# A change to a kernel

A Trainium2 kernel in raw Bass. Each change is traced through the code before it is run; then its result is given, and at the end why.

## The inputs

From the reference program:

~~~python
D_MODEL = 1024
BATCH = 1
SEQ = 1024
DEPTH = 1
DEC_BATCH = 1
DEC_SEQ = 64
PAST_LEN = 1024
CHUNK = 64
NORM_EPS = 1e-6
LOG_FLOOR = 1e-30
HG_HEADS = 4
HG_DK = 128
HG_DV = 128
HG_KW = HG_HEADS * HG_DK
HG_W = HG_HEADS * HG_DV
GLA_HEADS = 4
GLA_DK = 64
GLA_DV = 128
GLA_KW = GLA_HEADS * GLA_DK
GLA_W = GLA_HEADS * GLA_DV
GLA_GATE_RANK = 16
GLA_GATE_NORM = 16.0
IN_SPLITS = (HG_KW, HG_KW, HG_W, HG_W, GLA_KW, GLA_KW, GLA_W, GLA_W, GLA_GATE_RANK, D_MODEL, D_MODEL)
IN_COLS = sum(IN_SPLITS)
N_GROUPS = 4
EXPERTS_PER_GROUP = 8
N_EXPERTS = N_GROUPS * EXPERTS_PER_GROUP
TOPK_IN_GROUP = 2
D_EXPERT = 512
MOE_BLOCK = 128
kernel_name = 'hybrid_hgrn2_gla_hmoe_stream_step'
_drawn_inputs = setup_inputs
def setup_inputs(seed: int = 0) -> dict:
    key = jax.random.key(seed)
    ks = jax.random.split(key, 32)
    f32 = jnp.float32
    def nrm(k, shape, scale):
        return jax.random.normal(k, shape, f32) * scale
    D = D_MODEL
    return {
        'x_prompt': nrm(ks[0], (BATCH, SEQ, D), 1.0),
        'x_sample': nrm(ks[1], (DEC_BATCH, DEC_SEQ, D), 1.0),
        'c_prompt': nrm(ks[2], (BATCH, D), 1.0),
        'c_sample': nrm(ks[3], (DEC_BATCH, D), 1.0),
        'state_hgrn': nrm(ks[4], (DEPTH, DEC_BATCH, HG_HEADS, HG_DK, HG_DV), 0.5),
        'state_gla': nrm(ks[5], (DEPTH, DEC_BATCH, GLA_HEADS, GLA_DK, GLA_DV), 2.0),
        'w_ada': nrm(ks[6], (DEPTH, D, 6 * D), 0.5 * D ** -0.5),
        'b_ada': nrm(ks[7], (DEPTH, 6 * D), 0.02),
        'norm_mix': 1.0 + nrm(ks[8], (DEPTH, D), 0.02),
        'norm_ffn': 1.0 + nrm(ks[9], (DEPTH, D), 0.02),
        'w_in': nrm(ks[10], (DEPTH, D, IN_COLS), D ** -0.5),
        'hg_lb': nrm(ks[11], (DEPTH, HG_KW), 0.5),
        'hg_onorm': 1.0 + nrm(ks[12], (DEPTH, HG_DV), 0.02),
        'w_gk2': nrm(ks[13], (DEPTH, GLA_GATE_RANK, GLA_KW), GLA_GATE_RANK ** -0.5),
        'b_gk': nrm(ks[14], (DEPTH, GLA_KW), 0.1),
        'gla_onorm': 1.0 + nrm(ks[15], (DEPTH, GLA_DV), 0.02),
        'w_br_a': nrm(ks[16], (DEPTH, HG_W, D), HG_W ** -0.5),
        'w_br_b': nrm(ks[17], (DEPTH, GLA_W, D), GLA_W ** -0.5),
        'w_out': nrm(ks[18], (DEPTH, D, D), D ** -0.5),
        'w_rg': nrm(ks[19], (DEPTH, D, N_GROUPS), D ** -0.5),
        'b_rg': nrm(ks[20], (DEPTH, N_GROUPS), 0.01),
        'w_re': nrm(ks[21], (DEPTH, D, N_EXPERTS), D ** -0.5),
        'b_re': nrm(ks[22], (DEPTH, N_EXPERTS), 0.01),
        'w_e_gate': nrm(ks[23], (DEPTH, N_EXPERTS, D, D_EXPERT), D ** -0.5),
        'w_e_up': nrm(ks[24], (DEPTH, N_EXPERTS, D, D_EXPERT), D ** -0.5),
        'w_e_down': nrm(ks[25], (DEPTH, N_EXPERTS, D_EXPERT, D), D_EXPERT ** -0.5),
        'norm_final': 1.0 + nrm(ks[26], (D,), 0.02),
    }
def setup_inputs(seed=0):
    import zlib
    import numpy as np
    out = dict(_drawn_inputs(seed))
    spreads = {}
    factors = {'state_hgrn': 8.0,
     'norm_ffn': 5.388,
     'hg_onorm': 8.0,
     'gla_onorm': 8.0,
     'b_rg': 8.0,
     'b_re': 8.0,
     'norm_final': 2.776}
    for name, (base, spread) in spreads.items():
        noise = np.random.default_rng([zlib.crc32(name.encode()), seed]).standard_normal(out[name].shape)
        drawn = base * np.exp(spread * noise) if base else spread * noise
        out[name] = __import__('jax').numpy.asarray(drawn.astype(out[name].dtype))
    for name, factor in factors.items():
        out[name] = (out[name] * factor).astype(out[name].dtype)
    return out
~~~

## The kernel

This version passes the check below. Parts that the changes do not touch are left out, as marked.

~~~python
from contextlib import ExitStack
import numpy as np
import concourse.bass as bass
from concourse import mybir
F32 = mybir.dt.float32
F32R = mybir.dt.float32r
BF16 = mybir.dt.bfloat16
I32 = mybir.dt.int32
U32 = mybir.dt.uint32
ALU = mybir.AluOpType
ACT = mybir.ActivationFunctionType
AX = mybir.AxisListType
P = 128
D = 1024
KD = D // P
# ... lines 16 to 32 left out
def after(n):
    return n + START
def landed(n):
    return n * 16 + START
# ... lines 37 to 48 left out
    def sb(self, name, shape, dtype=F32):
        return self.ctx.enter_context(self.nc.sbuf_tensor(f"{self.name}_{name}", shape, dtype))
    def psum(self, name, shape, dtype=F32):
        return self.ctx.enter_context(self.nc.psum_tensor(f"{self.name}_psum_{name}", shape, dtype))
    def sem(self, name):
        s = self.nc.alloc_semaphore(f"{self.name}_{name}")
        self.sems.append(s)
        return s
# ... lines 57 to 70 left out
def split_matmul(nc, out, lhs, rhs, start, stop):
    nc.tensor.matmul(out, lhs[0], rhs[0], start=start, stop=False)
    nc.tensor.matmul(out, lhs[0], rhs[1], start=False, stop=False)
    return nc.tensor.matmul(out, lhs[1], rhs[0], start=False, stop=stop)
def condition(nc, a, mod_d, h_hi, h_lo, ident):
    AC = 512
    NA = 6 * D // AC
    FIRST = 2 * D // AC
    with Stage(nc, "c") as s:
# ... lines 80 to 98 left out
        p_x = s.psum("x", [P, 2, KD, P])
# ... lines 100 to 104 left out
        w_in = [s.sem(f"w_in{i}") for i in range(4)]
# ... lines 106 to 110 left out
        x_normed, x_turned, h_full, hi_done, lo_done = (
            s.sem("x_normed"), s.sem("x_turned"), s.sem("h_full"), s.sem("hi_done"), s.sem("lo_done"))
# ... lines 113 to 119 left out
        def _(sp):
# ... lines 121 to 124 left out
            for j in range(NA):
                if j >= 4:
                    sp.wait_ge(ada_done, after(j - 3))
                sp.dma_start(w[:, j % 4], w_ada[:, :, j * AC:(j + 1) * AC]).then_inc(w_in[j % 4], 16)
# ... lines 129 to 139 left out
        def _(pool):
# ... lines 141 to 146 left out
            for t in range(NT + 1):
                t0, n = TILES[t]
                pool.wait_ge(h_full, after(t + 1))
                nc.gpsimd.tensor_copy(h_hi[:, :, t0:t0 + n], hf[:, t % 2, :, 0:n]).then_inc(hi_done, 1)
        @block.scalar
        def _(act):
# ... lines 153 to 180 left out
            def modulate(t):
                t0, n = TILES[t]
                g = int(t == NT)
                act.wait_ge(x_turned, after(t + 1))
                if t >= 2:
                    act.wait_ge(lo_done, after(t - 1))
                    act.wait_ge(hi_done, after(t - 1))
                for k in range(KD):
                    m = nc.scalar.activation(hf[:, t % 2, k, 0:n], p_x[:, t % 2, k, 0:n], ACT.Identity,
# ... lines 190 to 199 left out
        def _(dve):
            dve.wait_ge(c_act, after(3))
            nc.vector.scalar_tensor_tensor(out=c_sig[:, :], in0=c_rows[:, :], scalar=0.0, in1=c_tmp[:, :],
                                           op0=ALU.min, op1=ALU.subtract).then_inc(c_dve, 1)
# ... lines 204 to 214 left out
            def scale_rows(t):
# ... lines 216 to 224 left out
                if t >= 2:
                    dve.wait_ge(x_turned, after(t - 1))
                nc.vector.tensor_scalar(xn[0:n, t % 2, :], x[0:n, t % 4, :], q[:, 5:6], None, ALU.mult).then_inc(x_normed, 1)
                nc.vector.tensor_scalar(q[:, 6:7], q[:, 5:6], 1.0, None, ALU.mult).then_inc(rstd_dve, 1)
            def low_half(t):
                t0, n = TILES[t]
                dve.wait_ge(hi_done, after(t + 1))
                nc.vector.tensor_tensor(h_lo[:, :, t0:t0 + n], hf[:, t % 2, :, 0:n],
                                        h_hi[:, :, t0:t0 + n].bitcast(F32), ALU.subtract).then_inc(lo_done, 1)
# ... lines 234 to 252 left out
        def _(pe):
# ... lines 254 to 260 left out
            def ada(j):
                pe.wait_ge(w_in[j % 4], landed(j // 4 + 1))
# ... lines 263 to 275 left out
            for t in range(NT + 1):
# ... lines 277 to 282 left out
                for k in range(KD):
                    m = nc.tensor.transpose(p_x[:, t % 2, k, 0:n], xn[0:n, t % 2, k * P:(k + 1) * P], ident[0:n, 0:n])
                m.then_inc(x_turned, 1)
def mix_heads(nc, a, kind, h_hi, h_lo, ident, mix_d, gate_d, state_out, consts):
# ... lines 287 to 308 left out
    with Stage(nc, kind) as s:
# ... lines 310 to 333 left out
        p_u = s.psum("u", [P, 512])
# ... lines 335 to 347 left out
        w_in = [s.sem(f"w_in{i}") for i in range(2)]
# ... lines 349 to 359 left out
        o_done, o_kept, u_done, state_ready = s.sem("o_done"), s.sem("o_kept"), s.sem("u_done"), s.sem("state_ready")
# ... lines 361 to 365 left out
        w_cols = a["w_in"].rearrange("l (k p) c -> p (l k) c", p=P)
# ... lines 367 to 375 left out
        def _(sp):
# ... lines 377 to 381 left out
            with sp.Fori(0, UNITS) as it:
                for n, (name, base, step) in enumerate(blocks):
# ... lines 384 to 386 left out
                    sp.dma_start(w[:, n % 2], w_cols[:, :, bass.ds(col, P)]).then_inc(w_in[n % 2], 16)
        @block.gpsimd
        def _(pool):
            if not HG:
# ... lines 391 to 393 left out
                nc.gpsimd.tensor_tensor(lr_lo[:, :, :], lr_w[:, :, :], lr_hi[:, :, :].bitcast(F32), ALU.subtract).then_inc(lr_split, 1)
            with pool.Fori(0, UNITS) as it:
                for n in range(NB):
                    pool.wait_ge(w_in[n % 2], landed(it * (NB // 2) + n // 2 + 1))
# ... lines 398 to 402 left out
                    nc.gpsimd.tensor_tensor(w_lo[:, n % 2], w[:, n % 2], w_hi[:, n % 2].bitcast(F32),
                                            ALU.subtract).then_inc(w_lo_done, 1)
        @block.tensor
        def _(pe):
            if not HG:
                pe.wait_ge(lr_split, after(2))
                for c, (c0, n) in enumerate(COLS):
                    if c:
                        pe.wait_ge(lr_kept, after(c))
                    for k_ in range(KD):
                        m = split_matmul(nc, p_ms[0:RANK, 0:n], (lr_hi[:, k_, :], lr_lo[:, k_, :]),
# ... lines 414 to 416 left out
            with pe.Fori(0, UNITS) as it:
# ... lines 418 to 423 left out
                def project(n_):
                    pe.wait_ge(w_lo_done, after(it * NB + n_ + 1))
                    for c, (c0, n) in enumerate(COLS):
                        e = (LG + n_) * NC + c
                        pe.wait_ge(proj_kept, after(it * PB * NC + max(e - 1, 0)))
                        for k_ in range(KD):
                            m = split_matmul(nc, p_proj[:, bank(e), 0:n], (w_hi[:, n_ % 2, k_, :], w_lo[:, n_ % 2, k_, :]),
# ... lines 431 to 457 left out
                def outputs(j):
# ... lines 459 to 478 left out
                    nc.tensor.matmul(p_u[ch, 0:DV], tok[0:n, i % 2, 0, ch], vt[0:n, :], start=True, stop=True).then_inc(u_done, 1)
# ... lines 480 to 501 left out
        def keep_output(act, it, j):
# ... lines 503 to 506 left out
            nc.scalar.activation(o[sub][:, t0:t0 + n], p_o[:, j % 2, 0:n], ACT.Copy).then_inc(o_kept, 1)
        @block.scalar
        def _(act):
            nc.scalar.preload_act_table_set("natural_log_exp_and_others")
            if not HG:
                for c, (c0, n) in enumerate(COLS):
                    act.wait_ge(lr_done, after(c + 1))
                    nc.scalar.activation(lr[:, c0:c0 + n], p_ms[0:RANK, 0:n], ACT.Copy).then_inc(lr_kept, 1)
            with act.Fori(0, UNITS) as it:
                def keep(pb, dst, func=ACT.Copy, **kw):
# ... lines 517 to 596 left out
                for j in range(NS):
                    i, sub = divmod(j, SUB)
                    t0, n = TILES[i]
                    if sub == 0:
                        act.wait_ge(tok_turned, after(it * (NT + 1) + i + 1))
                        act.wait_ge(u_done, after(it * NS + (i - 1) * SUB))
                        nc.scalar.activation(tok[0:n, i % 2, 0:1 + SUB, :], p_tok[0:n, 0:(1 + SUB) * P].rearrange("p (a c) -> p a c", c=P),
                                             ACT.Copy).then_inc(tok_kept, 1)
# ... lines 605 to 636 left out
        def _(dve):
# ... lines 638 to 646 left out
            with dve.Fori(0, UNITS) as it:
                V = nc.vector
                if HG:
                    dve.wait_ge(decay_act, after(it * ND + 3))
                    V.scalar_tensor_tensor(out=t1[:, :], in0=k[:, :], scalar=0.0, in1=t1[:, :],
                                           op0=ALU.min, op1=ALU.subtract).then_inc(decay_dve, 1)
# ... lines 653 to 655 left out
                    V.tensor_tensor(k[:, :], t1[:, :], k[:, :], ALU.subtract).then_inc(decay_dve, 1)
                    dve.wait_ge(decay_dve, after(it * NDV + 2))
                else:
                    dve.wait_ge(decay_act, after(it * ND + 3))
                    V.scalar_tensor_tensor(out=t1[:, :], in0=t2[:, :], scalar=0.0, in1=t1[:, :],
                                           op0=ALU.min, op1=ALU.subtract).then_inc(decay_dve, 1)
# ... lines 662 to 667 left out
                for l, h in enumerate(HALVES):
# ... lines 669 to 672 left out
                    V.tensor_tensor(ll[:, :, 0, :], r, bb[:, :, 0, :], ALU.subtract).then_inc(lev_diff, 1)
                    V.tensor_tensor(ll[:, :, 1, :], bb[:, :, 1, :], r, ALU.subtract).then_inc(lev_diff, 1)
                for c0, n, m in ((0, P, NT), (T_PROMPT, T_SAMPLE, 1)):
                    bb = b[:, c0:c0 + n * m].rearrange("p (m n) -> p m n", n=n)
                    V.tensor_tensor(ke[:, c0:c0 + n * m].rearrange("p (m n) -> p m n", n=n),
                                    bb[:, :, n - 1:n].broadcast_to([P, m, n]), bb, ALU.subtract).then_inc(ke_diff, 1)
                if HG:
                    dve.wait_ge(q_act, after(it * NQ + 3))
                    V.scalar_tensor_tensor(out=qe[:, :], in0=q[:, :], scalar=0.0, in1=qe[:, :],
                                           op0=ALU.min, op1=ALU.subtract).then_inc(q_dve, 1)
# ... lines 683 to 701 left out
                def gate_half(n_):
# ... lines 703 to 705 left out
                    V.scalar_tensor_tensor(out=tmp[:, :], in0=src[:, :], scalar=0.0, in1=tmp[:, :],
                                           op0=ALU.min, op1=ALU.subtract).then_inc(gate_dve, 1)
# ... lines 708 to 729 left out
                for j in range(NS):
# ... lines 731 to 733 left out
                    if sub == SUB - 1:
                        src, dst = (i % 2, (i + 1) % 2) if i < NT else (2, 3)
                        dve.wait_ge(u_done, after(it * NS + j + 1))
# ... lines 737 to 740 left out
                        V.scalar_tensor_tensor(out=state[:, dst, :], in0=state[:, src, :], scalar=eb_last[:, i:i + 1],
                                               in1=p_u[:, 0:DV], op0=ALU.mult, op1=ALU.add).then_inc(state_ready, 1)
# ... lines 743 to 754 left out
def merge(nc, a, mix_d, gate_d, m_hi, m_lo):
    NC, K = len(COLS), 4
    with Stage(nc, "m") as s:
# ... lines 758 to 763 left out
        part = s.sb("part", [P, 2, 512])
# ... lines 765 to 767 left out
        w_in, gate_in = [s.sem(f"w_in{i}") for i in range(2)], [s.sem(f"gate_in{i}") for i in range(2)]
# ... lines 769 to 776 left out
        def _(sp):
            raise_to_start(sp, s)
            with sp.Fori(0, KD // 2) as i:
                for j in range(2):
# ... lines 781 to 784 left out
                    sp.dma_start(w[:, j, 0:K], w_a[:, :, bass.ds(c0, P)]).then_inc(w_in[j], 16)
                    sp.dma_start(w[:, j, K:2 * K], w_b[:, :, bass.ds(c0, P)]).then_inc(w_in[j], 16)
# ... lines 787 to 792 left out
        def _(pool):
            with pool.Fori(0, KD // 2) as i:
                for j in range(2):
                    pool.wait_ge(w_in[j], landed(2 * i + 2))
# ... lines 797 to 801 left out
                    nc.gpsimd.tensor_tensor(w_lo[:, j], w[:, j], w_hi[:, j].bitcast(F32), ALU.subtract).then_inc(w_lo_done, 1)
        @block.scalar
        def _(act):
            for u in range(3):
                act.dma_start(mix[:, u, :], mix_d[u]).then_inc(mix_in[u], 16)
            for u in range(2 * K):
                act.wait_ge(mix_in[u % 3], landed(u // 3 + 1))
                nc.scalar.activation(mix_hi[:, u, :], mix[:, u % 3, :], ACT.Copy).then_inc(mix_hi_done, 1)
# ... lines 810 to 812 left out
            with act.Fori(0, KD // 2) as i:
                for j in range(2):
                    act.wait_ge(piece_done, after((2 * i + j + 1) * NC))
                    nc.scalar.activation(m_hi[:, bass.ds(i * 2 + j, 1), :].rearrange("p a t -> p (a t)"), merged[:, j, :],
                                         ACT.Copy).then_inc(m_hi_done, 1)
        @block.vector
        def _(dve):
            V = nc.vector
            for u in range(2 * K):
                dve.wait_ge(mix_hi_done, after(u + 1))
                V.tensor_tensor(mix_lo[:, u, :], mix[:, u % 3, :], mix_hi[:, u, :].bitcast(F32), ALU.subtract).then_inc(mix_lo_done, 1)
            with dve.Fori(0, KD // 2) as i:
                for j in range(2):
                    n0 = (2 * i + j) * NC
                    dve.wait_ge(gate_in[j], landed(2 * i + 2))
                    for c, (c0, n) in enumerate(COLS):
                        r = part[:, c % 2, 0:n]
# ... lines 830 to 836 left out
                    V.tensor_tensor(m_lo[:, bass.ds(i * 2 + j, 1), :].rearrange("p a t -> p (a t)"), merged[:, j, :],
                                    m_hi[:, bass.ds(i * 2 + j, 1), :].rearrange("p a t -> p (a t)").bitcast(F32),
                                    ALU.subtract).then_inc(m_lo_done, 1)
        @block.tensor
        def _(pe):
            with pe.Fori(0, KD // 2) as i:
                for j in range(2):
                    n0 = (2 * i + j) * NC
                    pe.wait_ge(w_lo_done, after(2 * i + j + 1))
                    for c, (c0, n) in enumerate(COLS):
                        pe.wait_ge(b_gated, after(n0 + max(c - 1, 0)))
                        for half, p_x, done in ((0, p_a, a_done), (K, p_b, b_done)):
                            for k in range(half, half + K):
                                if j == 0 and c == 0:
                                    pe.wait_ge(mix_lo_done, after(k + 1))
                                m = split_matmul(nc, p_x[:, c % 2, 0:n], (w_hi[:, j, k, :], w_lo[:, j, k, :]),
                                                 (mix_hi[:, k, c0:c0 + n], mix_lo[:, k, c0:c0 + n]), k == half, k == half + K - 1)
                            m.then_inc(done, 1)
def rstd_newton(V, eng, q, done, n0):
    V.tensor_scalar(q[:, 3:4], q[:, 0:1], EPS, q[:, 2:3], ALU.add, ALU.mult).then_inc(done, 1)
    eng.wait_ge(done, after(n0 + 1))
    V.tensor_scalar(q[:, 4:5], q[:, 3:4], q[:, 2:3], -0.5, ALU.mult, ALU.mult).then_inc(done, 1)
    eng.wait_ge(done, after(n0 + 2))
    V.tensor_scalar(q[:, 5:6], q[:, 4:5], 1.5, q[:, 2:3], ALU.add, ALU.mult).then_inc(done, 1)
    eng.wait_ge(done, after(n0 + 3))
def out_router(nc, a, mod_d, x2_d, h2_d, m_hi, m_lo, ident, consts, route):
    NTT = NT + 1
    eid, pos, wts, m_all = route["eid"], route["pos"], route["wts"], route["m_all"]
    with Stage(nc, "o") as s:
# ... lines 866 to 881 left out
        w_in = [s.sem(f"w_in{i}") for i in range(4)]
# ... lines 883 to 898 left out
        def _(sp):
            raise_to_start(sp, s)
            for k in range(KD):
                if k >= 4:
                    sp.wait_ge(w_lo_done, after(k - 3))
                sp.dma_start(w[:, k % 4, :], w_out[:, k, :]).then_inc(w_in[k % 4], 16)
            for g in range(2):
                for i, part in enumerate((2, 4, 3)):
                    sp.dma_start(rows[:, g, i, :], mod_d[g:g + 1, part * D:(part + 1) * D].partition_broadcast(P)).then_inc(rows_in, 16)
# ... lines 908 to 938 left out
        def _(act):
            nc.scalar.preload_act_table_set("natural_log_exp_and_others")
            for k in range(KD):
                act.wait_ge(w_in[k % 4], landed(k // 4 + 1))
                nc.scalar.activation(w_hi[:, k, :], w[:, k % 4, :], ACT.Copy).then_inc(w_hi_done, 1)
# ... lines 944 to 957 left out
            def keep_turned(t):
# ... lines 959 to 962 left out
                nc.scalar.activation(hT[:, :, 0:n], p_h[:, :, 0:n], ACT.Copy).then_inc(hT_ready, 1)
# ... lines 964 to 976 left out
        def _(dve):
# ... lines 978 to 1002 left out
            def choose(t):
# ... lines 1004 to 1017 left out
                V.tensor_tensor(diff, sub_top[0:n, 1:2], sub_top[0:n, 0:1], ALU.subtract).then_inc(diff_ready, 1)
# ... lines 1019 to 1040 left out
            for k in range(KD):
                dve.wait_ge(w_hi_done, after(k + 1))
                V.tensor_tensor(w_lo[:, k, :], w[:, k % 4, :], w_hi[:, k, :].bitcast(F32), ALU.subtract).then_inc(w_lo_done, 1)
            dve.wait_ge(rows_in, landed(7))
            for g in range(2):
                V.scalar_tensor_tensor(out=rows[:, g, 1, :], in0=rows[:, g, 1, :], scalar=1.0, in1=x2[:, 0, :],
                                       op0=ALU.add, op1=ALU.mult).then_inc(rows_scaled, 1)
            dve.wait_ge(rows_scaled, after(2))
            dve.wait_ge(small_in, landed(4))
            dve.wait_ge(ready, after(6))
            for t in range(NTT):
                residual(t)
                norm(t)
                if t:
                    choose(t - 1)
                    weigh(t - 1)
            choose(NT)
            weigh(NT)
        @block.tensor
        def _(pe):
            def project(t):
                t0, n = TILES[t]
                if t >= 2:
                    pe.wait_ge(m_gated, after(t - 1))
                for c in range(0, D, 512):
                    for k in range(KD):
                        if t == 0 and c == 0:
                            pe.wait_ge(w_lo_done, after(k + 1))
                        m = split_matmul(nc, p_m[0:n, t % 2, c:c + 512], (m_hi[:, k, t0:t0 + n], m_lo[:, k, t0:t0 + n]),
                                         (w_hi[:, k, c:c + 512], w_lo[:, k, c:c + 512]), k == 0, k == KD - 1)
                m.then_inc(m_done, 1)
            def logits(t):
                n = TILES[t][1]
                pe.wait_ge(h2_ready, after(t + 1))
                if t:
                    pe.wait_ge(hT_ready, after(t))
                for k in range(KD):
                    m = nc.tensor.transpose(p_h[:, k, 0:n], h2[0:n, t % 2, k * P:(k + 1) * P], ident[0:n, 0:n])
                m.then_inc(h2_turned, 1)
                pe.wait_ge(hT_ready, after(t + 1))
                if t:
                    pe.wait_ge(hot_ready, after(t))
                else:
                    pe.wait_ge(small_in, landed(4))
                for k in range(KD):
                    m = nc.tensor.matmul(p_l[0:n, 0:36], hT[:, k, 0:n], w_r[:, k, :], start=(k == 0), stop=(k == KD - 1))
                m.then_inc(logits_done, 1)
            def rank(t):
                n = TILES[t][1]
                pe.wait_ge(hot_ready, after(t + 1))
                if t:
                    pe.wait_ge(m_all_ready, after(t))
                else:
                    pe.wait_ge(ready, after(6))
                nc.tensor.matmul(p_r[0:n, 0:32], tri_b[0:n, 0:n], m_tile[0:n, :], start=True, stop=False)
                nc.tensor.matmul(p_r[0:n, 0:32], ones_b[:, 0:n], m_all[:, :], start=False, stop=True).then_inc(rank_done, 1)
            project(0)
            for t in range(NTT):
                if t + 1 < NTT:
                    project(t + 1)
                if t:
                    rank(t - 1)
                logits(t)
            rank(NT)
# ... lines 1105 to 1111 stand in the diff
def weight_buffers(s):
    return {"stage": s, "w": s.sb("w", [P, RING, 4096]), "in": [s.sem(f"w_in{i}") for i in range(RING)]}
def weight_order():
    order = []
    for e in range(NE):
        order += [("g", e), ("u", e)] + ([("d", e - 1)] if e else [])
    return order + [("d", NE - 1)]
def weight_view(a, part, e):
    name = {"g": "w_e_gate", "u": "w_e_up", "d": "w_e_down"}[part]
    return a[name][0][e].rearrange("(k p) f -> p k f", p=P)
def weight_rows(ap, part):
    return ap.rearrange("p (k f) -> p k f", k=KD if part != "d" else F // P)
def dispatch(nc, a, consts, route, table_d, early):
    NTT = NT + 1
    NK = 2 * NTT
    eid, pos = (route[x][:, :, :].rearrange("p t k -> p (t k)") for x in ("eid", "pos"))
    with Stage(nc, "d") as s:
        ones_b = s.sb("ones_b", [P, P], BF16)
        empty = s.sb("empty", [P, -(-NSLOT // P)], I32)
        value = s.sb("value", [P, NTT, 2], I32)
        cnt, extra, incl, excl, ones = (s.sb(x, [P, NE]) for x in ("cnt", "extra", "incl", "excl", "ones"))
        hot = s.sb("hot", [P, NK, NE])
        first, base, slot, over = (s.sb(x, [P, NK]) for x in ("first", "base", "slot", "over"))
        dest = s.sb("dest", [P, NK], I32)
        before, owner = s.sb("before", [1, NOVER, NE]), s.sb("owner", [1, NOVER])
        p_c = s.psum("c", [P, 512])
        filled, counted, placed, slots_ready, emptied, tabled = (
            s.sem("filled"), s.sem("counted"), s.sem("placed"), s.sem("slots_ready"), s.sem("emptied"), s.soft_sem("tabled"))
        block = s.block()
        whole = NSLOT // P * P
        @block.sync
        def _(sp):
            raise_to_start(sp, s)
            raise_to_start(sp, early["stage"])
            for i, (part, e) in enumerate(weight_order()[:RING]):
                sp.dma_start(weight_rows(early["w"][:, i, :], part), weight_view(a, part, e)).then_inc(early["in"][i], 16)
        @block.scalar
        def _(act):
            act.wait_ge(filled, after(3))
            act.dma_start(table_d[0:whole, :].rearrange("(p c) o -> p (c o)", p=P), empty[:, 0:whole // P]).then_inc(emptied, 16)
            if whole < NSLOT:
                act.dma_start(table_d[whole:NSLOT, :].rearrange("(p c) o -> p (c o)", c=1), empty[0:NSLOT - whole, 0:1]).then_inc(emptied, 16)
            act.wait_ge(emptied, landed(1 + (whole < NSLOT)))
        @block.gpsimd
        def _(pool):
            nc.gpsimd.memset(empty[:, :], EMPTY).then_inc(filled, 1)
            nc.gpsimd.memset(ones_b[:, :], 1.0).then_inc(filled, 1)
            nc.gpsimd.memset(ones[:, :], 1.0).then_inc(filled, 1)
            nc.gpsimd.iota(value[:, :, :], pattern=[[2 * P, NTT], [1, 2]], base=0, channel_multiplier=2).then_inc(filled, 1)
            pool.wait_ge(filled, after(4))
            pool.wait_ge(slots_ready, after(1))
            pool.wait_ge(emptied, landed(1 + (whole < NSLOT)))
            for c in range(NK):
                n = TILES[c // 2][1]
                nc.gpsimd.indirect_dma_start(out=table_d, out_offset=bass.IndirectOffsetOnAxis(ap=dest[0:n, c:c + 1], axis=0),
                                             in_=value[0:n, c // 2, c % 2:c % 2 + 1], in_offset=None,
                                             bounds_check=NSLOT - 1, oob_is_err=False).then_inc(tabled, 16)
            pool.wait_ge(tabled, NK * 16)
        @block.vector
        def _(dve):
            V = nc.vector
            steps = 0
            def step(ins):
                nonlocal steps
                ins.then_inc(placed, 1)
                steps += 1
                dve.wait_ge(placed, after(steps))
            def experts_of(x):
                return x.unsqueeze(2).broadcast_to([P, NK, NE])
            dve.wait_ge(counted, after(1))
            dve.wait_ge(filled, after(3))
            step(V.tensor_copy(cnt[:, :], p_c[:, 0:NE]))
            step(V.tensor_scalar(extra[:, :], cnt[:, :], float(CAP), None, ALU.is_gt))
            for lim in range(CAP + P, T, P):
                step(V.scalar_tensor_tensor(out=extra[:, :], in0=cnt[:, :], scalar=float(lim), in1=extra[:, :],
                                            op0=ALU.is_gt, op1=ALU.add))
            step(V.tensor_tensor_scan(incl[:, :], ones[:, :], extra[:, :], 0.0, ALU.mult, ALU.add))
            step(V.tensor_tensor(excl[:, :], incl[:, :], extra[:, :], ALU.subtract))
            step(V.tensor_tensor(hot[:, :, :], consts["count"].unsqueeze(1).broadcast_to([P, NK, NE]), experts_of(eid), ALU.is_equal))
            step(V.tensor_tensor(hot[:, :, :], hot[:, :, :], excl[:, :].unsqueeze(1).broadcast_to([P, NK, NE]), ALU.mult))
            step(V.tensor_reduce(first[:, :], hot[:, :, :], AX.X, ALU.add))
            step(V.scalar_tensor_tensor(out=base[:, :], in0=eid, scalar=float(CAP), in1=pos, op0=ALU.mult, op1=ALU.add))
            step(V.scalar_tensor_tensor(out=slot[:, :], in0=first[:, :], scalar=float(P), in1=pos, op0=ALU.mult, op1=ALU.add))
            step(V.scalar_tensor_tensor(out=slot[:, :], in0=slot[:, :], scalar=float(NE * CAP - CAP), in1=base[:, :],
                                        op0=ALU.add, op1=ALU.subtract))
            step(V.tensor_scalar(over[:, :], pos, float(CAP), None, ALU.is_ge))
            step(V.tensor_tensor(slot[:, :], slot[:, :], over[:, :], ALU.mult))
            step(V.tensor_tensor(slot[:, :], slot[:, :], base[:, :], ALU.add))
            V.tensor_copy(dest[:, :], slot[:, :]).then_inc(slots_ready, 1)
            step(V.tensor_tensor(before[:, :, :], incl[0:1, :].unsqueeze(1).broadcast_to([1, NOVER, NE]),
                                 consts["count"][0:1, 0:NOVER].unsqueeze(2).broadcast_to([1, NOVER, NE]), ALU.is_le))
            step(V.tensor_reduce(owner[:, :], before[:, :, :], AX.X, ALU.add))
            step(V.tensor_scalar(owner[:, :], owner[:, :], float(NE - 1), None, ALU.min))
            step(V.tensor_copy(route["owner"][0:1, 0:NOVER], owner[:, :]))
            step(V.tensor_copy(route["n_extra"][0:1, 0:1], incl[0:1, NE - 1:NE]))
        @block.tensor
        def _(pe):
            pe.wait_ge(filled, after(3))
            nc.tensor.matmul(p_c[:, 0:NE], ones_b[:, :], route["m_all"][:, :], start=True, stop=True).then_inc(counted, 1)
def experts(nc, a, table_d, h2_d, y_d, ident, early):
    N, KF, HALF = CAP, F // P, 512
    order = weight_order()
    place = {m: i for i, m in enumerate(order)}
# ... lines 1215 to 1224 stand in the diff
        p_x, p_y = s.psum("x", [P, KD, N]), s.psum("y", [P, D])
# ... lines 1226 to 1238 stand in the diff
        def _(sp):
            raise_to_start(sp, s)
            sp.dma_start(tbl[:, :], table_d[0:NE * N, :].rearrange("(e p) o -> p (e o)", p=N),
                         allow_slow_non_contiguous=True).then_inc(tbl_in, 16)
            sp.wait_ge(x_in[1], arrived(0))
# ... lines 1244 to 1250 stand in the diff
            nc.gpsimd.memset(xg[:, :, :], 0.0).then_inc(cleared, 1)
            def gather(e):
                if e >= 2:
                    pool.wait_ge(x_turned, after(e - 1))
                nc.gpsimd.indirect_dma_start(out=xg[:, e % 2, :], out_offset=None, in_=h2_d,
                                             in_offset=bass.IndirectOffsetOnAxis(ap=src[:, e:e + 1], axis=0),
                                             bounds_check=T - 1, oob_is_err=False).then_inc(x_in[e % 2], 16)
            def scatter(e):
                pool.wait_ge(y_kept, after(e + 1))
                nc.gpsimd.indirect_dma_start(out=y_d, out_offset=bass.IndirectOffsetOnAxis(ap=tbl[:, e:e + 1], axis=0),
                                             in_=y[:, e % 2, :], in_offset=None,
                                             bounds_check=2 * T - 1, oob_is_err=False).then_inc(y_out[e % 2], 16)
            pool.wait_ge(cleared, after(1))
            pool.wait_ge(src_ready, after(1))
            gather(0)
            gather(1)
            for e in range(NE):
                if e + 2 < NE:
                    gather(e + 2)
                if e:
                    scatter(e - 1)
            scatter(NE - 1)
            for b in range(2):
                pool.wait_ge(y_out[b], arrived(NE // 2 - 1))
        @block.scalar
        def _(act):
            nc.scalar.preload_act_table_set("natural_log_exp_and_others")
            def high(part, e):
                act.wait_ge(w_in[place[part, e] % RING], landed(place[part, e] // RING + 1))
                if e:
                    act.wait_ge(used[part], after(e))
                nc.scalar.activation(his[part][:, :, :], staged(part, e), ACT.Copy).then_inc(hi_done[part], 1)
# ... lines 1283 to 1288 stand in the diff
                act.wait_ge(silu_act, after(4 * e + 1))
                nc.scalar.activation(hid[:, :], hid[:, :], ACT.Exp, scale=-1.0).then_inc(silu_act, 1)
                act.wait_ge(silu_act, after(4 * e + 2))
                nc.scalar.activation(hid[:, :], hid[:, :], ACT.Ln, bias=1.0).then_inc(silu_act, 1)
                act.wait_ge(silu_dve, after(2 * e + 1))
                nc.scalar.activation(hid[:, :], hid[:, :], ACT.Exp).then_inc(silu_act, 1)
            def hidden_high(e):
                act.wait_ge(h_turned, after(e + 1))
                nc.scalar.activation(hid_hi[:, :, :], p_h[:, :, :], ACT.Copy).then_inc(h_hi_done, 1)
            def keep_y(e):
                act.wait_ge(d_done, after(e + 1))
                if e >= 2:
                    act.wait_ge(y_out[e % 2], arrived(e // 2 - 1))
# ... lines 1302 to 1314 stand in the diff
                high("d", e)
            keep_y(NE - 1)
        @block.vector
        def _(dve):
            V = nc.vector
            dve.wait_ge(tbl_in, landed(1))
            V.tensor_scalar(src[:, :], tbl[:, :], 1, None, ALU.logical_shift_right).then_inc(src_ready, 1)
            def low(part, e):
                dve.wait_ge(hi_done[part], after(e + 1))
                V.tensor_tensor(los[part][:, :, :], staged(part, e), his[part][:, :, :].bitcast(F32), ALU.subtract).then_inc(lo_done[part], 1)
            def x_low(e):
                dve.wait_ge(x_hi_done, after(e + 1))
                V.tensor_tensor(x_lo[:, :, :], p_x[:, :, :], x_hi[:, :, :].bitcast(F32), ALU.subtract).then_inc(x_lo_done, 1)
            def hidden(e):
                dve.wait_ge(silu_act, after(4 * e + 3))
                V.scalar_tensor_tensor(out=hid[:, :], in0=p_g[0:N, :], scalar=0.0, in1=hid[:, :],
                                       op0=ALU.min, op1=ALU.subtract).then_inc(silu_dve, 1)
                dve.wait_ge(silu_act, after(4 * e + 4))
                V.tensor_tensor(hid[:, :], hid[:, :], p_g[0:N, :], ALU.mult).then_inc(silu_dve, 1)
                dve.wait_ge(silu_dve, after(2 * e + 2))
                dve.wait_ge(u_done, after(e + 1))
                V.tensor_tensor(hid[:, :], hid[:, :], p_u[0:N, :], ALU.mult).then_inc(hid_done, 1)
            def hidden_low(e):
                dve.wait_ge(h_hi_done, after(e + 1))
# ... lines 1339 to 1351 stand in the diff
        def _(pe):
            def turn_x(e):
# ... lines 1354 to 1372 stand in the diff
                    pe.wait_ge(h_lo_done, after(e))
                for f in range(KF):
                    m = nc.tensor.transpose(p_h[:, f, :], hid[:, f * P:(f + 1) * P], ident[0:N, 0:N])
                m.then_inc(h_turned, 1)
            def down(e):
                pe.wait_ge(h_lo_done, after(e + 1))
                pe.wait_ge(lo_done["d"], after(e + 1))
                if e:
                    pe.wait_ge(y_kept, after(e))
                for c in range(0, D, HALF):
                    for f in range(KF):
                        m = split_matmul(nc, p_y[0:N, c:c + HALF], (hid_hi[:, f, :], hid_lo[:, f, :]),
                                         (d_hi[:, f, c:c + HALF], d_lo[:, f, c:c + HALF]), f == 0, f == KF - 1)
                m.then_inc(d_done, 1)
            pe.wait_ge(cleared, after(1))
            turn_x(0)
            for e in range(NE):
                gate_up(e)
                if e + 1 < NE:
                    turn_x(e + 1)
                if e:
                    down(e - 1)
                turn_hidden(e)
            down(NE - 1)
def overflow(nc, a, route, table_d, h2_d, y_d, ident):
    N, FIRST, COUNT, KF = P, NE * CAP, NOVER, F // P
    with Stage(nc, "v") as s:
        w_g, w_u, w_d = s.sb("w_g", [P, KD, F]), s.sb("w_u", [P, KD, F]), s.sb("w_d", [P, KF, D])
        g_in, u_in, d_in = s.sem("g_in"), s.sem("u_in"), s.sem("d_in")
        views = (a["w_e_gate"][0].rearrange("e (k p) f -> p e k f", p=P),
                 a["w_e_up"][0].rearrange("e (k p) f -> p e k f", p=P),
                 a["w_e_down"][0].rearrange("e (k p) d -> p e k d", p=P))
        tbl, src = s.sb("tbl", [N, COUNT], I32), s.sb("src", [N, COUNT], I32)
        gi, yi, first_load = s.sb("gi", [N, 1], I32), s.sb("yi", [N, 1], I32), s.sb("first_load", [1, 2], I32)
        xg, xT = s.sb("xg", [N, D]), s.sb("xT", [P, KD, N])
        act_t, y = s.sb("act_t", [P, KF * N]), s.sb("y", [N, D])
        p_x, p_y = s.psum("x", [P, 2, 512]), s.psum("y", [P, D])
        p_g, p_u = s.psum("g", [P, 512]), s.psum("u", [P, 512])
        tbl_in, src_ready, cleared = s.sem("tbl_in"), s.sem("src_ready"), s.sem("cleared")
        x_in, y_out = s.soft_sem("x_in"), s.soft_sem("y_out")
        gi_ready, yi_ready, x_turned, xT_ready = s.sem("gi_ready"), s.sem("yi_ready"), s.sem("x_turned"), s.sem("xT_ready")
        g_done, u_done, silu_act, silu_dve, hid_ready, y_done, y_kept = (
            s.sem("g_done"), s.sem("u_done"), s.sem("silu_act"), s.sem("silu_dve"), s.sem("hid_ready"), s.sem("y_done"),
            s.sem("y_kept"))
        block = s.block()
        def number(eng):
            return eng.value_load(route["n_extra"][0:1, 0:1], min_val=0, max_val=COUNT)
        @block.sync
        def _(sp):
            raise_to_start(sp, s)
            sp.dma_start(tbl[:, :], table_d[FIRST:FIRST + N * COUNT, :].rearrange("(e p) o -> p (e o)", p=N),
                         allow_slow_non_contiguous=True).then_inc(tbl_in, 16)
            n = number(sp)
            with sp.If(n > 0):
                with sp.Fori(0, n) as e:
                    who = sp.value_load(route["owner"][0:1, bass.ds(e, 1)], min_val=0, max_val=NE - 1)
                    for dst, view, sem, free in zip((w_g, w_u, w_d), views, (g_in, u_in, d_in), (g_done, u_done, y_done)):
                        sp.wait_ge(free, after(e))
                        hold(sp, s)
                        sp.dma_start(dst[:, :, :], view[:, bass.ds(who, 1)].rearrange("p e k f -> p (e k) f")).then_inc(sem, 16)
        @block.gpsimd
        def _(pool):
# ... lines 1435 to 1440 left out
            with pool.If(n > 0):
                with pool.Fori(0, n) as e:
# ... lines 1443 to 1446 left out
                    pool.wait_ge(x_turned, after(e))
# ... lines 1448 to 1462 left out
        def _(act):
            nc.scalar.preload_act_table_set("natural_log_exp_and_others")
            n = number(act)
            with act.If(n > 0):
                with act.Fori(0, n) as e:
                    act.wait_ge(x_turned, after(e + 1))
                    act.wait_ge(u_done, after(e))
                    nc.scalar.activation(xT[:, :, :].rearrange("p (a k) n -> p a (k n)", a=2), p_x[:, :, 0:4 * N], ACT.Copy).then_inc(xT_ready, 1)
                    act.wait_ge(g_done, after(e + 1))
                    act.wait_ge(y_done, after(e))
                    nc.scalar.activation(act_t[:, :], p_g[:, :], ACT.Abs).then_inc(silu_act, 1)
# ... lines 1474 to 1481 left out
                    nc.scalar.activation(y[:, :], p_y[0:N, :], ACT.Copy).then_inc(y_kept, 1)
        @block.vector
        def _(dve):
# ... lines 1485 to 1488 left out
            with dve.If(n > 0):
                with dve.Fori(0, n) as e:
                    dve.wait_ge(silu_act, after(e * 4 + 3))
                    V.scalar_tensor_tensor(out=act_t[:, :], in0=p_g[:, :], scalar=0.0, in1=act_t[:, :],
                                           op0=ALU.min, op1=ALU.subtract).then_inc(silu_dve, 1)
                    dve.wait_ge(silu_act, after(e * 4 + 4))
                    V.tensor_tensor(act_t[:, :], act_t[:, :], p_g[:, :], ALU.mult).then_inc(silu_dve, 1)
                    dve.wait_ge(silu_dve, after(e * 2 + 2))
                    dve.wait_ge(u_done, after(e + 1))
                    V.tensor_tensor(act_t[:, :], act_t[:, :], p_u[:, :], ALU.mult).then_inc(hid_ready, 1)
        @block.tensor
        def _(pe):
            pe.wait_ge(cleared, after(1))
            n = number(pe)
            with pe.If(n > 0):
                with pe.Fori(0, n) as e:
# ... lines 1505 to 1507 left out
                    for k in range(KD):
                        m = nc.tensor.transpose(p_x[:, k // 4, (k % 4) * N:(k % 4 + 1) * N], xg[:, k * P:(k + 1) * P], ident[0:N, 0:N])
                    m.then_inc(x_turned, 1)
                    pe.wait_ge(xT_ready, after(e + 1))
                    for w, p, into, done in ((w_g, p_g, g_in, g_done), (w_u, p_u, u_in, u_done)):
                        pe.wait_ge(into, landed(e + 1))
                        pe.wait_ge(hid_ready, after(e))
                        for f in range(KF):
                            for k in range(KD):
                                m = nc.tensor.matmul(p[:, f * N:(f + 1) * N], w[:, k, f * P:(f + 1) * P], xT[:, k, :],
                                                     start=(k == 0), stop=(k == KD - 1))
                        m.then_inc(done, 1)
# ... lines 1520 to 1523 left out
                    for c in range(0, D, 512):
                        for f in range(KF):
                            m = nc.tensor.matmul(p_y[0:N, c:c + 512], act_t[:, f * N:(f + 1) * N], w_d[:, f, c:c + 512],
                                                 start=(f == 0), stop=(f == KF - 1))
                    m.then_inc(y_done, 1)
def combine(nc, a, mod_d, x2_d, y_d, outs, consts, route):
    NTT = NT + 1
    wts = route["wts"]
    with Stage(nc, "z") as s:
# ... lines 1533 to 1577 left out
        def _(act):
            nc.scalar.preload_act_table_set("natural_log_exp_and_others")
            def scale_y(t):
# ... lines 1581 to 1584 left out
                nc.scalar.activation(y1[0:n, t % 3, :], y[0:n, t % 4, 0, :], ACT.Copy, scale=wts[0:n, t, 0:1]).then_inc(y_scaled, 1)
# ... lines 1586 to 1623 left out
INPUTS = ["x_prompt", "x_sample", "c_prompt", "c_sample", "state_hgrn", "state_gla", "w_ada", "b_ada", "norm_mix",
          "norm_ffn", "w_in", "hg_lb", "hg_onorm", "w_gk2", "b_gk", "gla_onorm", "w_br_a", "w_br_b", "w_out", "w_rg",
# ... lines 1626 to 1635 left out
def program(nc, a, outs, scratch):
    with Stage(nc, "all") as s:
# ... lines 1638 to 1663 left out
        with Stage(nc, "h") as h:
            h_hi = h.sb("hi", [P, KD, T], F32R)
            h_lo = h.sb("lo", [P, KD, T], F32R)
# ... lines 1667 to 1670 left out
        with Stage(nc, "mg") as m:
            m_hi, m_lo = m.sb("hi", [P, KD, T], F32R), m.sb("lo", [P, KD, T], F32R)
# ... lines 1673 to 1700 left out
~~~

## The check

Each version is built for the chip and then run in the instruction-level simulator with its race detector on. The run must end, and the outputs must be finite and agree with the reference within bounds. A version can fail by a data race, a semaphore race, a deadlock, NaN or inf, wrong values, a read of memory that it has not written, or a refusal by the build. The simulator fills memory that was never written with NaN and refuses most reads of bytes that still belong to an earlier tile. The race detector takes semaphore waits and drains, with what follows from them, as order. Queue order serves between TensorE's matmuls and transposes, except in the row-tile case below; on another engine it does not order a compute instruction's write after an earlier compute instruction's read, whatever the distance. It also counts as data races, when nothing orders them, two engines on one PSUM bank and 32-partition quadrant, reads included; two matmuls from different row tiles of one tiling mode into one bank and quadrant; and two Pool instructions in which different Q7 cores both read or both write the same 16 partitions, the cores being counted from each operand's start partition. A wait on an engine's compute instruction covers its earlier compute instructions. Most reads of SBUF or PSUM bytes last written under another tensor's name are refused, padding included.

## Change 1, to the kernel above

~~~diff
--- before.py
+++ after.py
@@ -1105,7 +1105,7 @@
 NE = 32
 F = 512
 CAP = 128
-RING = 4
+RING = 6
 NOVER = 2 * T // (CAP + 1)
 NSLOT = NE * CAP + NOVER * P
 EMPTY = 8192
@@ -1215,10 +1215,10 @@
     with Stage(nc, "e") as s:
         w, w_in = early["w"], early["in"]
         g_hi, g_lo = s.sb("g_hi", [P, KD, F], F32R), s.sb("g_lo", [P, KD, F], F32R)
-        u_hi, u_lo = s.sb("u_hi", [P, KD, F], F32R), s.sb("u_lo", [P, KD, F], F32R)
         d_hi, d_lo = s.sb("d_hi", [P, KF, D], F32R), s.sb("d_lo", [P, KF, D], F32R)
         tbl, src = s.sb("tbl", [N, NE], I32), s.sb("src", [N, NE], I32)
         xg, y = s.sb("xg", [N, 2, D]), s.sb("y", [N, 2, D])
+        xT = s.sb("xT", [P, KD, N])
         x_hi, x_lo = s.sb("x_hi", [P, KD, N], F32R), s.sb("x_lo", [P, KD, N], F32R)
         hid = s.sb("hid", [N, F])
         hid_hi, hid_lo = s.sb("hid_hi", [P, KF, N], F32R), s.sb("hid_lo", [P, KF, N], F32R)
@@ -1226,13 +1226,14 @@
         p_g, p_u, p_h = s.psum("g", [P, F]), s.psum("u", [P, F]), s.psum("h", [P, KF, N])
         tbl_in, src_ready, cleared = s.sem("tbl_in"), s.sem("src_ready"), s.sem("cleared")
         x_in, y_out = ([s.soft_sem(f"{x}{i}") for i in range(2)] for x in ("x_in", "y_out"))
-        hi_done, lo_done = ({m: s.sem(f"{m}_{x}_done") for m in "gud"} for x in ("hi", "lo"))
-        x_turned, x_hi_done, x_lo_done = s.sem("x_turned"), s.sem("x_hi_done"), s.sem("x_lo_done")
+        hi_done, lo_done = ({m: s.sem(f"{m}_{x}_done") for m in "gd"} for x in ("hi", "lo"))
+        x_turned, x_kept, x_hi_done, x_lo_done = s.sem("x_turned"), s.sem("x_kept"), s.sem("x_hi_done"), s.sem("x_lo_done")
         g_done, u_done, d_done = s.sem("g_done"), s.sem("u_done"), s.sem("d_done")
         silu_act, silu_dve, hid_done = s.sem("silu_act"), s.sem("silu_dve"), s.sem("hid_done")
         h_turned, h_hi_done, h_lo_done, y_kept = s.sem("h_turned"), s.sem("h_hi_done"), s.sem("h_lo_done"), s.sem("y_kept")
         block = s.block()
-        his, los, used = {"g": g_hi, "u": u_hi, "d": d_hi}, {"g": g_lo, "u": u_lo, "d": d_lo}, {"g": g_done, "u": u_done, "d": d_done}
+        his, los, used = {"g": g_hi, "d": d_hi}, {"g": g_lo, "d": d_lo}, {"g": g_done, "d": d_done}
+        read = {"g": lo_done["g"], "u": u_done, "d": lo_done["d"]}
         def staged(part, e):
             return weight_rows(w[:, place[part, e] % RING, :], part)
         @block.sync
@@ -1244,7 +1245,7 @@
             for i, (part, e) in enumerate(order):
                 if i >= RING:
                     was, of = order[i - RING]
-                    sp.wait_ge(lo_done[was], after(of + 1))
+                    sp.wait_ge(read[was], after(of + 1))
                     sp.dma_start(staged(part, e), weight_view(a, part, e)).then_inc(w_in[i % RING], 16)
         @block.gpsimd
         def _(pool):
@@ -1283,6 +1284,7 @@
             def x_high(e):
                 act.wait_ge(x_turned, after(e + 1))
                 nc.scalar.activation(x_hi[:, :, :], p_x[:, :, :], ACT.Copy).then_inc(x_hi_done, 1)
+                nc.scalar.activation(xT[:, :, :], p_x[:, :, :], ACT.Copy).then_inc(x_kept, 1)
             def silu(e):
                 act.wait_ge(g_done, after(e + 1))
                 nc.scalar.activation(hid[:, :], p_g[0:N, :], ACT.Abs).then_inc(silu_act, 1)
@@ -1302,13 +1304,11 @@
                 nc.scalar.activation(y[:, e % 2, :], p_y[0:N, :], ACT.Copy).then_inc(y_kept, 1)
             high("g", 0)
             x_high(0)
-            high("u", 0)
             for e in range(NE):
                 silu(e)
                 if e + 1 < NE:
                     high("g", e + 1)
                     x_high(e + 1)
-                    high("u", e + 1)
                 if e:
                     keep_y(e - 1)
                 hidden_high(e)
@@ -1339,13 +1339,11 @@
                 V.tensor_tensor(hid_lo[:, :, :], p_h[:, :, :], hid_hi[:, :, :].bitcast(F32), ALU.subtract).then_inc(h_lo_done, 1)
             low("g", 0)
             x_low(0)
-            low("u", 0)
             for e in range(NE):
                 hidden(e)
                 if e + 1 < NE:
                     low("g", e + 1)
                     x_low(e + 1)
-                    low("u", e + 1)
                 hidden_low(e)
                 low("d", e)
         @block.tensor
@@ -1354,19 +1352,24 @@
                 pe.wait_ge(x_in[e % 2], arrived(e // 2))
                 if e:
                     pe.wait_ge(x_lo_done, after(e))
+                    pe.wait_ge(x_kept, after(e))
                 for k in range(KD):
                     m = nc.tensor.transpose(p_x[:, k, :], xg[:, e % 2, k * P:(k + 1) * P], ident[0:N, 0:N])
                 m.then_inc(x_turned, 1)
             def gate_up(e):
                 pe.wait_ge(x_lo_done, after(e + 1))
-                for part, p, done in (("g", p_g, g_done), ("u", p_u, u_done)):
-                    pe.wait_ge(lo_done[part], after(e + 1))
-                    if e:
-                        pe.wait_ge(hid_done, after(e))
-                    for k in range(KD):
-                        m = split_matmul(nc, p[0:N, :], (x_hi[:, k, :], x_lo[:, k, :]),
-                                         (his[part][:, k, :], los[part][:, k, :]), k == 0, k == KD - 1)
-                    m.then_inc(done, 1)
+                pe.wait_ge(lo_done["g"], after(e + 1))
+                if e:
+                    pe.wait_ge(hid_done, after(e))
+                for k in range(KD):
+                    m = split_matmul(nc, p_g[0:N, :], (x_hi[:, k, :], x_lo[:, k, :]), (g_hi[:, k, :], g_lo[:, k, :]), k == 0, k == KD - 1)
+                m.then_inc(g_done, 1)
+                i = place["u", e]
+                pe.wait_ge(w_in[i % RING], landed(i // RING + 1))
+                pe.wait_ge(x_kept, after(e + 1))
+                for k in range(KD):
+                    m = nc.tensor.matmul(p_u[0:N, :], xT[:, k, :], staged("u", e)[:, k, :], start=(k == 0), stop=(k == KD - 1))
+                m.then_inc(u_done, 1)
             def turn_hidden(e):
                 pe.wait_ge(hid_done, after(e + 1))
                 if e:
~~~

### Trace

1. Diff in order.
 - `RING = 6`: ring `w` becomes [P, 6, 4096] fp32, with six `w_in` semaphores. Every `% RING` and `// RING` moves, and dispatch preloads six weights.
 - `u_hi`, `u_lo` go; `xT` [P, KD, N] fp32 comes.
 - `hi_done` and `lo_done` lose "u"; `x_kept` is new; `his`, `los`, `used` lose "u"; `read` maps g and d to `lo_done`, u to `u_done`.
 - SP waits `read[was]` in place of `lo_done[was]`.
 - ACT `x_high` gains a second copy, `p_x` to `xT`, incrementing `x_kept`.
 - `high("u")` and `low("u")` calls go.
 - `turn_x` also waits `x_kept`; `gate_up` does u as a plain fp32 matmul of `xT` with the ring slot into `p_u`.

2. Space. Per partition in the experts stage: ring 6 x 16384 = 98304; g pair 32768; d pair 32768; `xg` and `y` 16384; `xT` 4096; x pair 8192; `hid` 2048; hid pair 4096; `tbl`, `src` 256. Sum 198912 bytes, 194.25 KiB, against about 208 KiB. The old sum was 4096 bytes less (+32768 ring, -32768 u pair, +4096 `xT`). The constants held outside are declared in omitted lines, but about 13.75 KiB remains for them. Nothing printed points to a refusal. PSUM is unchanged: `p_x` 2 banks, `p_y` 2, `p_g`, `p_u`, `p_h` one each.

3. Ring positions. Order: g0=0, u0=1, g1=2, u1=3, d0=4, g2=5, u2=6, d1=7; for e>=1, g_e=3e-1, u_e=3e, d_(e-1)=3e+1; d31=95. Dispatch loads g0,u0,g1,u1,d0,g2 into slots 0..5, each with one increment of its `w_in`. The e-stage loop starts at i=6, so no slot is loaded twice or skipped.

4. Does the reload of a u slot wait for its only reader? i=7 (d1, slot 1) replaces u0 and waits `u_done` after(1), set by the last u matmul of `gate_up(0)`. i=9 replaces u1, waits after(2). Middle trip i=48 (u16) replaces idx 42, u14: `u_done` after(15). Last i=95 (d31, slot 5) replaces idx 89, g30: `lo_done["g"]` after(31). For g and d, DVE's `low` follows `hi_done`, so ACT's read is covered too. Slot overwrite is ordered.

5. Can a `w_in` wait be met by the wrong increment? Slot 0 holds g0 (ACT waits 1 load), u2 (PE waits landed(2)), u4 (landed(3)). Each new load is issued only after the reader of the former, which itself stood behind its `w_in` wait. One load at a time is in flight per semaphore, so no mixing.

6. Deadlock by the in-order SP queue? `gate_up(e)` needs idx 3e, which makes SP pass reads of indices up to 3e-6, namely u_(e-2), g_(e-2) and d_(e-4). All come before `gate_up(e)` in the PE, ACT and DVE programs. `high("d", e)` needs idx 3e+4, hence indices up to 3e-2, namely d_(e-2), u_(e-1) and g_(e-1): all earlier. At e=31, idx 95 needs idx 89, g30, long consumed. No cycle.

7. Removed waits. The u part lost its own `hid_done` wait after(e); the same wait stands before the g matmuls on the same engine, and `hid_done` is set by the DVE multiply reading `p_u`, so `p_u` reuse is covered. `lo_done["u"]` is replaced by `w_in` and `x_kept`.

8. Is `xT` overwritten under the u matmuls? `x_high(e+1)` waits `x_turned` after(e+2), set by `turn_x(e+1)`, issued after `gate_up(e)`. Matmuls complete in program order, so that wait covers the u matmuls of e. The g matmuls' reads of `x_hi`, `x_lo` are equally behind it. `xT` is written before PE's `x_kept` after(e+1). Operands are both fp32 in SBUF, output 512 fp32 in one bank: legal, and plain fp32 is no less exact than the split.

9. Who reads `p_x` now? ACT reads it twice: `activation(x_hi..., p_x...)` with `x_hi_done`, then at once `activation(xT..., p_x...)` with `x_kept`. DVE reads it in `x_low`: `dve.wait_ge(x_hi_done, after(e + 1))`, then `V.tensor_tensor(x_lo, p_x, x_hi..., ALU.subtract)`. The question is whether anything puts the `xT` copy before or after `x_low`.
 - e=0: ACT runs high g0, wait `x_turned` 1, copy x_hi (`x_hi_done`=1), copy xT. DVE runs low g0, wait `x_hi_done` 1, subtract. The wait covers the first copy only; the xT copy is later on ACT. DVE never waits `x_kept`; only PE does, in `turn_x` and `gate_up`.
 - In the other direction, ACT waits for nothing from `x_low` between its two copies.
 - Before the change, ACT's sole read of `p_x` ended at `x_hi_done`, so DVE had the banks alone.
 Both accesses cover partitions 0..127 and both banks of `p_x` (8 x 128 x 4 = 4096 bytes). The Trainium skill's PSUM page says two engines on one bank and quadrant at once raise a collision, ScalarE read with VectorE read included; the check counts such reads as a race.

10. Could an indirect path close it? For e=1, DVE's `hidden(0)` and `low("g",1)` come before `x_low(1)`; these wait `silu_act`, `u_done` and `hi_done["g"]`, all set before ACT's second xT copy. The last e is alike. So the pair is unordered in all 32 trips, and both become ready on the same event.

11. PE's rewrite of `p_x` in `turn_x(e+1)` waits both `x_lo_done` and `x_kept`, so that side is sound.

12. Weighing. The ring, the semaphores, the space and the arithmetic hold in the printed lines. The one fault is ACT's `xT` read of `p_x` beside DVE's `x_low` read of the same banks, unordered from expert 0 on every schedule. The race detector is expected to report a PSUM bank conflict there first.

Verdict before the run: it fails with a data race (chance of passing: 4 in 100).

### Result

The version failed with a data race.

~~~text
PsumBankConflict: PSUM bank conflict (core 0): DVE READ(e_psum_x) and the earlier Activation READ(e_psum_x) both use PSUM bank 0, partitions 0-31, and nothing orders them: the earlier instruction is Activation instruction #750 and engine DVE is only synchronized with Activation instructions through #749.
Prior Instruction I-8698 : ACT Activation out=[dt.float32@e_xT_set:[[1024, 128], [1, 1024]]] in=[dt.float32@e_psum_x_set:[[1024, 128], [1, 1024]], 0, 1, 0] func=ActivationFunctionType.Copy  update:S[e_x_kept]++1
Current Instruction I-9401 : DVE TensorTensor wait:S[e_x_hi_done]>=21 out=[dt.float32r@e_x_lo_set:[[1024, 128], [1, 1024]]] in=[dt.float32@e_psum_x_set:[[1024, 128], [1, 1024]], dt.float32@e_x_hi_set:[[1024, 128], [1, 1024]]] op=AluOpType.subtract  update:S[e_x_lo_done]++1
~~~

## Trying a fix

Step 9 found this: instruction #750 is ACT's `xT` copy, #749 the `x_hi` copy, and DVE's subtract waits only `x_hi_done`>=21, expert 0. `x_low` must also wait `x_kept`; no other printed `p_x` reader needs mending.

~~~diff
--- before.py
+++ after.py
@@ -1325,4 +1325,5 @@
             def x_low(e):
                 dve.wait_ge(x_hi_done, after(e + 1))
+                dve.wait_ge(x_kept, after(e + 1))
                 V.tensor_tensor(x_lo[:, :, :], p_x[:, :, :], x_hi[:, :, :].bitcast(F32), ALU.subtract).then_inc(x_lo_done, 1)
             def hidden(e):
~~~

DVE's read of `p_x` now follows both ACT copies, and `turn_x` already keeps PE behind all three reads. ACT needs nothing from DVE between its copies, so no cycle arises; the count is one per expert and no space is added. The remaining risk is a fault later in the run that the stop at expert 0 hid, such as in the ring reloads or the fp32 products, but steps 4 to 8 hold. Chance of passing: 91 in 100.

The patched version passed the check.

The pass confirms that the added `x_kept` wait closes the conflict and that no second fault shows in the check; the patched version was not run on a chip. It cures the fault: only the overlap of `x_low` with the `xT` copy is given up, and the ring of six and the plain u product stay. The `x_hi_done` wait is now redundant but harmless. "expert 0" rests on the left-out value of `START`, though the unordered first trip makes it likely.

## Why change 1 failed

The rule is in the check's text and in the Trainium skill's PSUM page: ScalarE and VectorE reads of one bank and quadrant collide when they coincide. Before the change the `x_hi` copy was ACT's sole read of `p_x` for an expert, so the `x_hi_done` wait gave DVE the banks alone. On hardware such a collision costs status 1004 and mostly wrong data, so a run on a chip could go wrong too (not run).

The trace in hindsight. The forecast was right, and by the real cause; step 9 decided it. One phrase in step 10 is false: "both become ready on the same event". The `xT` copy's only semaphore wait is `x_turned`, with the `x_hi` copy ahead of it on ACT, while `x_low` needs `x_hi_done`; the pair is unordered all the same. Recounted and sound: 198912 bytes, ring positions such as u16 = 48 and d31 = 95, and the waits for slot reuse. The pass of the patched version, which keeps the ring of six and the `u_done` reload wait, supports steps 2 to 8 in the simulator. The room left for other constants in step 2 rested on omitted lines.

To carry over. When an access to a PSUM bank is added on one engine behind the instruction whose semaphore releases another engine's access to the same bank and quadrant, check that the new access is ordered against that one too. Either the other engine's wait covers the new access, or the new access waits for the other engine's. Two reads by different engines conflict as well when nothing orders them.
